# A change to a kernel

A Trainium2 kernel in Tile. Each change is traced through the code before it is run; then its result is given, and at the end why.

## The inputs

From the reference program:

~~~python
D_MODEL = 1024
BATCH = 1
SEQ = 512
DEPTH = 2
CHUNK = 64
MIX_WIDTH = D_MODEL
SSM_WIDTH = MIX_WIDTH // 2
SSM_GROUP_CH = 16
SSM_GROUPS = SSM_WIDTH // SSM_GROUP_CH
SSM_STATE = 64
DT_MIN = 1e-3
DT_MAX = 1e-1
ATTN_WIDTH = MIX_WIDTH - SSM_WIDTH
HEAD_DIM = 64
N_HEADS = ATTN_WIDTH // HEAD_DIM
Q_BLOCK = 128
IN_WIDTH = SSM_WIDTH + 3 * ATTN_WIDTH + N_HEADS
PEER_HEADS = 8
PEER_N_KEYS = 128
PEER_EXPERTS = PEER_N_KEYS * PEER_N_KEYS
PEER_TOPK = 16
PEER_QUERY_DIM = 128
PEER_HALF = PEER_QUERY_DIM // 2
PEER_BLOCK = 128
RMS_EPS = 1e-6
kernel_name = "hybrid_s5_fox_peer_trunk"
~~~

The reference program's inputs, by name, type and shape:

~~~text
x: float32 [1, 512, 1024]
norm1_g: float32 [2, 1024]
w_in: float32 [2, 1024, 2056]
ssm_lambda_re: float32 [2, 32, 64]
ssm_lambda_im: float32 [2, 32, 64]
ssm_log_dt: float32 [2, 32]
ssm_b_re: float32 [2, 32, 64, 16]
ssm_b_im: float32 [2, 32, 64, 16]
ssm_c_re: float32 [2, 32, 16, 64]
ssm_c_im: float32 [2, 32, 16, 64]
ssm_d: float32 [2, 32, 16]
ssm_w_glu: float32 [2, 512, 512]
ssm_b_glu: float32 [2, 512]
fox_b_f: float32 [2, 8]
g_ssm_out: float32 [2, 512]
g_attn_out: float32 [2, 512]
w_o: float32 [2, 1024, 1024]
norm2_g: float32 [2, 1024]
peer_w_q: float32 [2, 1024, 1024]
peer_keys: float32 [2, 8, 2, 128, 64]
peer_u: float32 [2, 16384, 1024]
peer_v: float32 [2, 16384, 1024]
norm_f: float32 [1024]
~~~

## The kernel

This version passes the check below.

~~~python
import math
from contextlib import ExitStack
import concourse.bass as bass
import concourse.tile as tile
from concourse import mybir
from concourse._compat import with_exitstack
F32 = mybir.dt.float32
F32R = mybir.dt.float32r
BF = mybir.dt.bfloat16
I32 = mybir.dt.int32
U32 = mybir.dt.uint32
AF = mybir.ActivationFunctionType
OP = mybir.AluOpType
AX = mybir.AxisListType
PSUM = bass.MemoryType.PSUM
DRAM = bass.MemoryType.DRAM
L, S, D = 2, 512, 1024
TB = S // 128
KD = D // 128
NPR = 16
NT = 384
NTB = NT // 128
NBLK = 128
NAHEAD = 96
GLAG = 2
STB, TMB = 1, 1
AHEAD = 100
EPS = 1e-6
NEG = -3.0e38
C_GS, C_GA, C_BG = 0, 4, 8
NCOL = 12
class Net:
    def __init__(s, ctx, tc, a):
        s.tc, s.nc, s.a = tc, tc.nc, a
        s.keep = ctx.enter_context(tc.tile_pool(name="keep", bufs=1))
        s.sb = s.keep
        s.dr = ctx.enter_context(tc.tile_pool(name="dr", bufs=1, space=DRAM))
        s.n = 0
        s.flip = 0
    def t(s, tag, shape, dt=F32, bufs=1):
        s.n += 1
        return s.sb.tile([128] + list(shape), dt, name=f"{tag}_{s.n}", tag=tag, bufs=bufs)
    def phase(s, name):
        net = s
        class P:
            def __enter__(self):
                net.n += 1
                self.outer = net.sb
                self.pool = net.tc.tile_pool(name=f"{name}_{net.n}", bufs=1, reuse_waits="tile")
                net.sb = self.pool.__enter__()
                return net.sb
            def __exit__(self, *e):
                net.sb = self.outer
                return self.pool.__exit__(*e)
        return P()
    def k(s, tag, shape, dt=F32, bufs=1):
        s.n += 1
        return s.keep.tile([128] + list(shape), dt, name=f"{tag}_{s.n}", tag=tag, bufs=bufs)
    def tm(s, tag, shape, dt=F32, bufs=1):
        s.n += 1
        return s.mix.tile([128] + list(shape), dt, name=f"{tag}_{s.n}", tag=tag, bufs=bufs)
    def psum(s, name):
        net = s
        class P:
            def __enter__(self):
                net.n += 1
                self.pool = net.tc.tile_pool(name=f"{name}_{net.n}", bufs=1, space=PSUM, reuse_waits="tile")
                net.ps = self.pool.__enter__()
            def __exit__(self, *e):
                return self.pool.__exit__(*e)
        return P()
    BANKS = dict(pj=4, p5=2, pt=2, pa=2, pb=6)
    def p(s, tag):
        s.n += 1
        return s.ps.tile([128, 512], F32, name=f"{tag}_{s.n}", tag=tag, bufs=s.BANKS[tag])
    def evac(s, out, in_):
        s.flip ^= 1
        if s.flip:
            s.nc.scalar.activation(out, in_, AF.Copy)
        else:
            s.nc.vector.tensor_copy(out, in_)
    def consts(s):
        nc, a = s.nc, s.a
        io = s.t("io", [128])
        nc.gpsimd.iota(io, pattern=[[1, 128]], base=0, channel_multiplier=0,
                       allow_small_or_imprecise_dtypes=True)
        rel = s.t("rel", [128])
        nc.gpsimd.iota(rel, pattern=[[1, 128]], base=0, channel_multiplier=-1,
                       allow_small_or_imprecise_dtypes=True)
        s.iota = io
        s.ident = s.t("ident", [128])
        nc.vector.tensor_scalar(s.ident, rel, 0.0, None, op0=OP.is_equal)
        s.identb = s.t("identb", [128], BF)
        nc.vector.tensor_copy(s.identb, s.ident)
        s.maskb = s.t("maskb", [128], BF)
        nc.vector.tensor_scalar(s.maskb, rel, 0.0, -1.0e30, op0=OP.is_gt, op1=OP.mult)
        s.ones = s.t("ones", [8])
        nc.vector.memset(s.ones, 1.0)
        s.half = s.t("half", [2])
        nc.vector.memset(s.half, 0.0)
        nc.vector.memset(s.half[0:64, 0:1], 1.0)
        nc.vector.memset(s.half[64:128, 1:2], 1.0)
        s.nhalf = s.t("nhalf", [2])
        nc.vector.tensor_scalar(s.nhalf, s.half, -1.0, None, op0=OP.mult)
        s.r4 = s.t("r4", [L, NPR])
        s.wi = 0
        s.cols = s.t("cols", [L, NCOL])
        nc.sync.dma_start(s.cols, a["cols"])
        s.fb = s.t("fb", [L])
        nc.sync.dma_start(s.fb[0:8], a["fox_b"])
    def load_x(s):
        s.h = s.k("h", [TB, D])
        xr = s.a["x"].rearrange("(b p) d -> p b d", p=128)
        for b in range(TB):
            s.nc.sync.dma_start(s.h[:, b], xr[:, b])
    def wload(s, src, shape):
        raw = s.k("raw", [1024], bufs=5)
        v = s.view(raw, shape)
        s.nc.sync.dma_start(v, src)
        return raw, shape
    def wsplit(s, w, pool=False):
        raw, shape = w
        hi = s.k("hi", [1024], F32R, bufs=3)
        lo = s.k("lo", [1024], F32R, bufs=3)
        eng = s.nc.gpsimd if pool else s.nc.vector
        with s.tc.high_priority(offset=AHEAD):
            s.nc.scalar.activation(hi, raw, AF.Copy)
            ins = eng.tensor_tensor(lo, raw, hi, op=OP.subtract)
        if pool:
            s.pace = ins
        return s.view(hi, shape), s.view(lo, shape)
    @staticmethod
    def view(x, shape):
        if len(shape) == 2:
            return x.rearrange("p (a b) -> p a b", a=shape[0])
        return x
    def stream(s, specs, depth=2, ahead=3):
        raws, out = {}, {}
        n = len(specs)
        def fetch(i):
            for k in range(i, min(i + ahead, n)):
                if k not in raws:
                    raws[k] = s.wload(*specs[k][:2])
            for k in range(i, min(i + depth, n)):
                if k not in out:
                    out[k] = s.wsplit(raws[k], specs[k][2] if len(specs[k]) > 2 else False)
        for i in range(n):
            fetch(i)
            yield out.pop(i)
    def mm3(s, ps, lh, ll, rh, rl, start, stop):
        mm = s.nc.tensor.matmul
        mm(ps, lh, rh, start=start, stop=False)
        mm(ps, lh, rl, start=False, stop=False)
        mm(ps, ll, rh, start=False, stop=stop)
    def rstd(s, ssq, n, width):
        nc = s.nc
        m = s.k("rs_m", [16], bufs=4)[:, :n]
        nc.vector.tensor_scalar(m, ssq, 1.0 / width, EPS, op0=OP.mult, op1=OP.add)
        q = s.k("rs_q", [16], bufs=4)[:, :n]
        nc.scalar.activation(q, m, AF.Sqrt)
        r = s.k("rs_r", [16], bufs=4)[:, :n]
        nc.vector.reciprocal(r, q)
        return r
    def norm_T(s, gain, gb, xt, xb, pt):
        nc = s.nc
        nc.scalar.dma_start(gb, bass.AP(tensor=gain.tensor, offset=gain.offset + s.l * D, ap=[[0, 128], [1, D]]))
        x1 = s.k("x1", [KD, S], F32R)
        x2 = s.k("x2", [KD, S], F32R)
        for b in range(TB):
            ts = slice(b * 128, (b + 1) * 128)
            ssq = s.k("ssq", [16], bufs=4)
            xn = s.t(xt[b % len(xt)], [D], bufs=xb)
            nc.scalar.activation(xn, s.h[:, b], AF.Square, accum_out=ssq[:, 0:1])
            r = s.rstd(ssq[:, 0:1], 1, D)
            nc.vector.scalar_tensor_tensor(xn, s.h[:, b], r, gb, op0=OP.mult, op1=OP.mult)
            for q in range(2):
                p = s.p(pt)
                for k in range(4):
                    nc.tensor.transpose(p[:, k * 128:(k + 1) * 128], xn[:, (4 * q + k) * 128:(4 * q + k + 1) * 128],
                                        s.ident)
                pk = p.rearrange("p (k t) -> p k t", k=4)
                nc.scalar.activation(x1[:, 4 * q:4 * q + 4, ts], pk, AF.Copy)
                nc.vector.tensor_tensor(x2[:, 4 * q:4 * q + 4, ts], pk, x1[:, 4 * q:4 * q + 4, ts], op=OP.subtract)
        s.x1, s.x2 = x1, x2
        return xn
    def s5_prep(s, l, engs, ptag):
        nc, a = s.nc, s.a
        v = nc.vector
        scr = s.dr.tile([128, 7, NPR, 128], F32, name=f"s5p{l}", tag=f"s5p{l}")
        s.s5p[l] = scr
        sm = s.t("psm", [64, NPR])
        idx = [0]
        def new():
            idx[0] += 1
            return sm[:, idx[0] - 1]
        lr, li, dt = new(), new(), new()
        nc.sync.dma_start(lr, a["lam_re"][l])
        nc.sync.dma_start(li, a["lam_im"][l])
        ld = a["log_dt"]
        for g in range(2):
            nc.sync.dma_start(dt[g * 64:(g + 1) * 64],
                              bass.AP(tensor=ld.tensor, offset=ld.offset + l * 2 * NPR + g,
                                      ap=[[0, 64], [2, NPR]]))
        bc = s.t("pbc", [4, NPR, 16])
        for i, n in enumerate(("b_re", "b_im", "c_re", "c_im")):
            nc.sync.dma_start(bc[:, i], a[n][l])
        dsk = s.t("pdsk", [NPR])
        for j in range(4):
            nc.sync.dma_start(dsk[32 * j:32 * j + 32], a["d_skip"][l])
        nc.scalar.activation(dt, dt, AF.Exp)
        mag, th = new(), new()
        v.tensor_mul(mag, lr, dt)
        nc.scalar.activation(mag, mag, AF.Exp)
        v.tensor_mul(th, li, dt)
        M = 12582912.0
        P1, P2 = 6.28125, 0.0019350051879882812
        P3 = 2 * math.pi - P1 - P2
        def trig(shift):
            k, r = new(), new()
            v.tensor_scalar(k, th, 1.0 / (2 * math.pi), shift / (2 * math.pi), op0=OP.mult, op1=OP.add)
            v.tensor_scalar(k, k, M, M, op0=OP.add, op1=OP.subtract)
            v.scalar_tensor_tensor(r, k, -P1, th, op0=OP.mult, op1=OP.add)
            v.scalar_tensor_tensor(r, k, -P2, r, op0=OP.mult, op1=OP.add)
            v.scalar_tensor_tensor(r, k, -P3, r, op0=OP.mult, op1=OP.add)
            if shift:
                v.tensor_scalar(r, r, shift, None, op0=OP.add)
            v.tensor_scalar(r, r, math.pi, -math.pi, op0=OP.min, op1=OP.max)
            nc.scalar.activation(r, r, AF.Sin)
            return r
        si = trig(0.0)
        co = trig(math.pi / 2)
        t1, t2 = new(), new()
        v.tensor_mul(t1, si, si)
        v.tensor_mul(t2, co, co)
        v.tensor_add(t1, t1, t2)
        v.tensor_scalar(t1, t1, -0.5, 1.5, op0=OP.mult, op1=OP.add)
        v.tensor_mul(si, si, t1)
        v.tensor_mul(co, co, t1)
        def cmul(o, x, y):
            q1, q2 = new(), new()
            v.tensor_mul(q1, x[0], y[0])
            v.tensor_mul(q2, x[1], y[1])
            v.tensor_sub(o[0], q1, q2)
            v.tensor_mul(q1, x[0], y[1])
            v.tensor_mul(q2, x[1], y[0])
            v.tensor_add(o[1], q1, q2)
            idx[0] -= 2
            return o
        a1 = (new(), new())
        v.tensor_mul(a1[0], mag, co)
        v.tensor_mul(a1[1], mag, si)
        a2 = cmul((new(), new()), a1, a1)
        a3 = cmul((new(), new()), a2, a1)
        a4 = cmul((new(), new()), a2, a2)
        v.tensor_mul(t1, mag, mag)
        v.tensor_mul(s.r4[:, l], t1, t1)
        v.tensor_mul(t1, lr, lr)
        v.tensor_mul(t2, li, li)
        v.tensor_add(t1, t1, t2)
        v.reciprocal(t2, t1)
        nr, q = new(), new()
        v.tensor_scalar(nr, a1[0], -1.0, None, op0=OP.add)
        z = (new(), new())
        v.tensor_mul(q, nr, lr)
        v.tensor_mul(t1, a1[1], li)
        v.tensor_add(q, q, t1)
        v.tensor_mul(z[0], q, t2)
        v.tensor_mul(q, a1[1], lr)
        v.tensor_mul(t1, nr, li)
        v.tensor_sub(q, q, t1)
        v.tensor_mul(z[1], q, t2)
        e1 = cmul((new(), new()), (co, si), (co, si))
        pw = [cmul((new(), new()), e1, e1)]
        for _ in range(6):
            pw.append(cmul((new(), new()), pw[-1], pw[-1]))
        for qd in range(4):
            ps = slice(4 * qd, 4 * qd + 4)
            eng = engs[qd % len(engs)]
            E = s.t("pE", [2, 4, 128])
            T = s.t("pT", [2, 4, 128])
            eng.memset(E[:, 0, :, 0:1], 1.0)
            eng.memset(E[:, 1, :, 0:1], 0.0)
            n = 1
            for cur in pw:
                bcast = [c[:, ps, None].to_broadcast([128, 4, n]) for c in cur]
                x = [E[:, i, :, 0:n] for i in range(2)]
                o = [E[:, i, :, n:2 * n] for i in range(2)]
                tt = [T[:, i, :, 0:n] for i in range(2)]
                tt2 = [T[:, i, :, 64:64 + n] for i in range(2)]
                eng.tensor_tensor(tt[0], x[0], bcast[0], op=OP.mult)
                eng.tensor_tensor(tt[1], x[1], bcast[1], op=OP.mult)
                eng.tensor_tensor(tt2[0], x[0], bcast[1], op=OP.mult)
                eng.tensor_tensor(tt2[1], x[1], bcast[0], op=OP.mult)
                eng.tensor_tensor(o[0], tt[0], tt[1], op=OP.subtract)
                eng.tensor_tensor(o[1], tt2[0], tt2[1], op=OP.add)
                n *= 2
            nc.scalar.dma_start(scr[:, 0:2, ps], E)
            W = s.t("pW", [8, 4, 16])
            Pc = s.t("pT", [2, 4, 4, 16])
            b16 = lambda x: x[:, ps, None].to_broadcast([128, 4, 16])
            y = [bc[:, i, ps] for i in range(4)]
            def cm16(o0, o1, x, y0, y1, neg=False):
                w = s.wi = (s.wi + 1) % 2
                q1, q2, q3, q4 = (W[:, 4 * w + i] for i in range(4))
                v.tensor_mul(q1, b16(x[0]), y0)
                v.tensor_mul(q2, b16(x[1]), y1)
                v.tensor_mul(q3, b16(x[0]), y1)
                v.tensor_mul(q4, b16(x[1]), y0)
                v.tensor_sub(o0, q1, q2)
                if neg:
                    v.scalar_tensor_tensor(o1, q3, -1.0, q4, op0=OP.mult, op1=OP.subtract)
                else:
                    v.tensor_add(o1, q3, q4)
            P = [s.t(f"pP{i}", [4, 4, 2, 16]) for i in range(2)]
            bb = [Pc[:, i, :, 3] for i in range(2)]
            cm16(bb[0], bb[1], z, y[0], y[1])
            for j, ap in ((2, a1), (1, a2), (0, a3)):
                cm16(Pc[:, 0, :, j], Pc[:, 1, :, j], ap, bb[0], bb[1])
            def spread(o, x, m):
                v.tensor_tensor(o.rearrange("p r j g h -> p (r j) g h"),
                                x.rearrange("p r j h -> p (r j) h")[:, :, None, :].to_broadcast([128, 4 * m, 2, 16]),
                                s.half[:, None, :, None].to_broadcast([128, 4 * m, 2, 16]), op=OP.mult)
            for i in range(2):
                spread(P[i], Pc[:, i], 4)
            Cc = s.t("pT", [2, 4, 4, 16])
            for j, ap in enumerate((a1, a2, a3, a4)):
                cm16(Cc[:, 0, :, j], Cc[:, 1, :, j], ap, y[2], y[3], True)
            W2 = s.t("pE", [2, 4, 4, 2, 16])
            for i in range(2):
                spread(W2[:, i], Cc[:, i], 4)
            nc.scalar.dma_start(scr[:, 4:6, ps], W2.rearrange("p i r a b c -> p i r (a b c)"))
            Cb = s.t("pC", [2, 4, 2, 16])
            for i in range(2):
                v.tensor_tensor(Cb[:, i], y[2 + i][:, :, None, :].to_broadcast([128, 4, 2, 16]),
                                (s.half, s.nhalf)[i][:, None, :, None].to_broadcast([128, 4, 2, 16]), op=OP.mult)
            W1 = s.t("pT", [2, 4, 128])
            for i in range(2):
                p = s.p(ptag)
                for r in range(4):
                    nc.tensor.transpose(p[:, r * 128:(r + 1) * 128],
                                        P[i][:, r].rearrange("p a b c -> p (a b c)"), s.ident)
                s.evac(W1[:, i].rearrange("p a b -> p (a b)"), p)
            nc.scalar.dma_start(scr[:, 2:4, ps], W1)
            W3 = s.t("pW3", [4, 4, 32])
            nc.gpsimd.memset(W3, 0.0)
            kp = s.p(ptag)
            kv = kp[:, 0:128].rearrange("p (r c) -> p r c", r=4)
            for r in range(4):
                for i in range(2):
                    nc.tensor.matmul(kv[:, r], P[i][:, r].rearrange("p a b c -> p (a b c)"),
                                     Cb[:, i, r].rearrange("p a b -> p (a b)"), start=(i == 0), stop=(i == 1))
            v.tensor_copy(W3[:, :, 3], kv)
            for j in (2, 1, 0):
                for jj in range(j + 1):
                    src = 32 * (3 - j + jj)
                    v.tensor_copy(W3[32 * jj:32 * jj + 32, :, j], kv[src:src + 32])
            dg = s.t("pC", [4, 32])
            for j in range(4):
                pr = slice(32 * j, 32 * j + 32)
                v.tensor_mul(dg[pr], dsk[pr, ps, None].to_broadcast([32, 4, 32]),
                             s.ident[pr, None, 32 * j:32 * j + 32].to_broadcast([32, 4, 32]))
                v.tensor_add(W3[pr, :, j], W3[pr, :, j], dg[pr])
            nc.scalar.dma_start(scr[:, 6, ps], W3.rearrange("p r a b -> p r (a b)"))
            yield
    def mixer(s):
        nc, a, l = s.nc, s.a, s.l
        v = nc.vector
        qa = [s.t(f"q{i}", [2, S]) for i in range(4)]
        ka = None
        s.norm_T(a["norm1_g"], s.t("gt", [D]), ("k0", "k1", "k2", "k3"), 1, "pj")
        x1, x2 = s.x1, s.x2
        wv = a["w_in"][l].rearrange("(k p) c -> p k c", p=128)
        specs = [(wv[:, 2 * i:2 * i + 2, 0:512], [2, 512]) for i in range(4)]
        for cb in [16] + list(range(4, 12)):
            specs.append((wv[:, :, 128 * cb:128 * cb + 128], [8, 128]))
        specs += [(wv[:, 2 * i:2 * i + 2, 1536:2048], [2, 512]) for i in range(4)]
        ws = s.stream(specs)
        un = s.t("un", [NPR, 4, 32])
        pu = [s.p("pj") for _ in range(4)]
        for i in range(4):
            wh, wl = next(ws)
            for kk in range(2):
                k = 2 * i + kk
                for j in range(4):
                    s.mm3(pu[j], x1[:, k, j::4], x2[:, k, j::4], wh[:, kk], wl[:, kk], k == 0, k == 7)
        for j in range(4):
            s.evac(un[:, :, j], pu[j].rearrange("p (r c) -> p r c", r=NPR))
        if l == 0:
            with s.phase("prep"):
                list(s.s5_prep(0, (nc.vector, nc.gpsimd), "pt"))
        gT = s.t("gt", [4, 512])
        with s.phase("s5"):
            s.s5(un, gT)
            pf = s.p("pj")
            wh, wl = next(ws)
            for k in range(KD):
                s.mm3(pf, wh[:, k], wl[:, k], x1[:, k], x2[:, k], k == 0, k == 7)
            fz = s.t("fz", [2, S])
            f0, f1 = fz[0:8, 0], fz[0:8, 1]
            v.tensor_scalar(f0, pf[0:8], s.fb[0:8, l:l + 1], None, op0=OP.add)
            nc.scalar.activation(f1, f0, AF.Abs)
            nc.scalar.activation(f1, f1, AF.Exp, scale=-1.0)
            nc.scalar.activation(f1, f1, AF.Ln, bias=1.0)
            v.scalar_tensor_tensor(f0, f0, 0.0, f1, op0=OP.min, op1=OP.subtract)
            v.tensor_tensor_scan(f1, s.ones[0:8, 0:1].to_broadcast([8, S]), f0, 0.0, op0=OP.mult, op1=OP.add)
            v.tensor_scalar(f0, f1, -1.0, None, op0=OP.mult)
            ka = [s.tm(f"k{i}", [2, S]) for i in range(4)]
            for i in range(4):
                nc.gpsimd.memset(qa[i][64:66], 1.0)
                nc.gpsimd.memset(ka[i][64:66], 1.0)
                nc.scalar.dma_start(qa[i][64:65], f1[2 * i:2 * i + 2])
                nc.scalar.dma_start(ka[i][65:66], f0[2 * i:2 * i + 2])
            for cb in range(8):
                wh, wl = next(ws)
                p = s.p("pj")
                for k in range(KD):
                    s.mm3(p, wh[:, k], wl[:, k], x1[:, k], x2[:, k], k == 0, k == 7)
                for hh in range(2):
                    hd = 2 * (cb % 4) + hh
                    src = p[64 * hh:64 * hh + 64]
                    if cb < 4:
                        nc.scalar.activation(qa[hd // 2][0:64, hd % 2], src, AF.Copy, scale=0.125)
                    else:
                        v.tensor_copy(ka[hd // 2][0:64, hd % 2], src)
            vv = s.tm("v", [TB, 512])
            pv = [s.p("pj") for _ in range(4)]
            for i in range(4):
                wh, wl = next(ws)
                for kk in range(2):
                    k = 2 * i + kk
                    for b in range(4):
                        sl = slice(b * 128, b * 128 + 128)
                        s.mm3(pv[b], x1[:, k, sl], x2[:, k, sl], wh[:, kk], wl[:, kk], k == 0, k == 7)
            for b in range(4):
                s.evac(vv[:, b], pv[b])
            s.glu(gT)
        with s.phase("att"):
            op = s.out_proj()
            s.attention(qa, ka, vv, op)
            for _ in op:
                pass
    def s5(s, un, gT):
        nc, l = s.nc, s.l
        v = nc.vector
        scr = s.s5p[l]
        for qd in range(4):
            w = s.t("s1", [7, 512], bufs=2)
            nc.sync.dma_start(w.rearrange("p c (r x) -> p c r x", r=4), scr[:, :, 4 * qd:4 * qd + 4])
            pu = s.p("p5")
            for r in range(4):
                nc.tensor.transpose(pu[:, r * 128:(r + 1) * 128],
                                    un[:, 4 * qd + r].rearrange("p a b -> p (a b)"), s.ident)
            U = s.t("u", [512], bufs=2)
            nc.scalar.activation(U, pu, AF.Copy)
            pw = [s.p("p5"), s.p("p5")]
            for r in range(4):
                sl = slice(r * 128, r * 128 + 128)
                for i in range(2):
                    nc.tensor.matmul(pw[i][:, sl], w[:, 2 + i, sl], U[:, sl], start=True, stop=True)
            co, si = w[:, 0], w[:, 1]
            st = s.t("st", [2, 512], bufs=2)
            tmp = lambda: s.t("tm", [512], bufs=2)
            t0, t1 = tmp(), tmp()
            v.tensor_mul(st[:, 0], pw[0], co)
            v.tensor_mul(t0, pw[1], si)
            v.tensor_add(st[:, 0], st[:, 0], t0)
            v.tensor_mul(st[:, 1], pw[1], co)
            v.tensor_mul(t1, pw[0], si)
            v.tensor_sub(st[:, 1], st[:, 1], t1)
            for r in range(4):
                sl = slice(r * 128, r * 128 + 128)
                d0 = s.r4[:, l, 4 * qd + r:4 * qd + r + 1].to_broadcast([128, 128])
                for i in range(2):
                    v.tensor_tensor_scan(st[:, i, sl], d0, st[:, i, sl], 0.0, op0=OP.mult, op1=OP.add)
            ss = s.t("ss", [2, 4, 132], bufs=2)
            nc.gpsimd.memset(ss[:, :, :, 0:1], 0.0)
            o = [ss[:, i, :, 1:129] for i in range(2)]
            q4 = lambda x: x.rearrange("p (r c) -> p r c", r=4)
            t0, t1 = tmp(), tmp()
            v.tensor_mul(o[0], q4(st[:, 0]), q4(co))
            v.tensor_mul(t0, st[:, 1], si)
            v.tensor_sub(o[0], o[0], q4(t0))
            v.tensor_mul(o[1], q4(st[:, 1]), q4(co))
            v.tensor_mul(t1, st[:, 0], si)
            v.tensor_add(o[1], o[1], q4(t1))
            py = s.p("pt")
            for r in range(4):
                sl = slice(r * 128, r * 128 + 128)
                nc.tensor.matmul(py[:, sl], ss[:, 0, r, 0:128], w[:, 4, sl], start=True, stop=False)
                nc.tensor.matmul(py[:, sl], ss[:, 1, r, 0:128], w[:, 5, sl], start=False, stop=False)
                nc.tensor.matmul(py[:, sl], U[:, sl], w[:, 6, sl], start=False, stop=True)
            gn = s.t("tm", [4, 128], bufs=2)
            nc.scalar.activation(gn.rearrange("p j (r c) -> p r j c", r=4),
                                 py.rearrange("p (r j c) -> p r j c", r=4, j=4), AF.Gelu_apprx_tanh)
            pg = s.p("pt")
            for j in range(4):
                nc.tensor.transpose(pg[:, j * 128:(j + 1) * 128], gn[:, j], s.ident)
            s.evac(gT[:, qd].rearrange("p (c j) -> p j c", j=4), pg.rearrange("p (j c) -> p j c", j=4))
    def glu(s, gT):
        nc, a, l = s.nc, s.a, s.l
        wg = [s.wload(a["w_glu"][l].rearrange("(k p) c -> p k c", p=128)[:, 2 * i:2 * i + 2], [2, 512])[0]
              for i in range(2)]
        sg = s.t("s1", [4, 512], bufs=2)
        for c in range(4):
            p = s.p("pt")
            for k in range(4):
                nc.tensor.matmul(p, wg[k // 2][:, (k % 2) * 512 + c * 128:(k % 2) * 512 + c * 128 + 128],
                                 gT[:, k], start=(k == 0), stop=(k == 3))
            nc.scalar.activation(sg[:, c], p, AF.Sigmoid, bias=s.cols[:, l, C_BG + c:C_BG + c + 1])
        for c in range(4):
            nc.vector.tensor_mul(gT[:, c], gT[:, c], sg[:, c])
        sq = s.t("s1", [4, 512], bufs=2)
        nc.scalar.activation(sq, gT, AF.Square)
        p = s.p("pt")
        for b in range(TB):
            for c in range(4):
                nc.tensor.matmul(p[:, 8 * b:8 * b + 8], sq[:, c, b * 128:b * 128 + 128], s.ones,
                                 start=(c == 0), stop=(c == 3))
        r = s.rstd(p[:, 0:32:8], TB, 512)
        s.r_ssm = [r[:, b:b + 1] for b in range(TB)]
        s.m1 = s.k("x1", [KD, S], F32R)
        s.m2 = s.k("x2", [KD, S], F32R)
        for c in range(4):
            g = s.cols[:, l, C_GS + c:C_GS + c + 1]
            nc.scalar.activation(s.m1[:, c], gT[:, c], AF.Copy, scale=g)
            nc.vector.scalar_tensor_tensor(s.m2[:, c], gT[:, c], g, s.m1[:, c], op0=OP.mult, op1=OP.subtract)
    def attention(s, qa, ka, vv, op):
        nc, a, l = s.nc, s.a, s.l
        v = nc.vector
        ya = s.t("ya", [4, 512])
        for hp in range(4):
            po = s.p("pt")
            for hh in range(2):
                hd = 2 * hp + hh
                PT = s.t("pt", [4, 512], bufs=2)
                for qb in range(TB):
                    kl = (qb + 1) * 128
                    qs = slice(qb * 128, kl)
                    p = s.p("pj")
                    nc.tensor.matmul(p[:, :kl], qa[hp][0:66, hh, qs], ka[hp][0:66, hh, :kl], start=True, stop=False)
                    nc.tensor.matmul(p[:, qs], s.identb, s.maskb, start=False, stop=True)
                    st = s.t("ast", [4], bufs=8)
                    v.tensor_reduce(st[:, 0:1], p[:, :kl], AX.X, OP.max, negate=True)
                    P = s.t("p", [512], bufs=6)
                    nc.scalar.activation(P[:, :kl], p[:, :kl], AF.Exp, bias=st[:, 0:1], accum_out=st[:, 1:2])
                    v.reciprocal(st[:, 2:3], st[:, 1:2])
                    v.tensor_scalar(P[:, :kl], P[:, :kl], st[:, 2:3], None, op0=OP.mult)
                    pt = s.p("p5")
                    for kb in range(qb + 1):
                        nc.tensor.transpose(pt[:, kb * 128:(kb + 1) * 128], P[:, kb * 128:(kb + 1) * 128], s.ident)
                    s.evac(PT[:, 0:qb + 1, qs], pt[:, :kl].rearrange("p (a b) -> p a b", b=128))
                o = po[64 * hh:64 * hh + 64]
                for kb in range(TB):
                    nc.tensor.matmul(o[:, kb * 128:], vv[:, kb, hd * 64:hd * 64 + 64], PT[:, kb, kb * 128:],
                                     start=(kb == 0), stop=(kb == 3))
            s.evac(ya[:, hp], po)
            next(op)
            next(op)
        sq = s.t("pt", [4, 512], bufs=2)
        nc.scalar.activation(sq, ya, AF.Square)
        p = s.p("pj")
        for b in range(TB):
            for c in range(4):
                nc.tensor.matmul(p[:, 8 * b:8 * b + 8], sq[:, c, b * 128:b * 128 + 128], s.ones,
                                 start=(c == 0), stop=(c == 3))
        r = s.rstd(p[:, 0:32:8], TB, 512)
        s.r_att = [r[:, b:b + 1] for b in range(TB)]
        for c in range(4):
            g = s.cols[:, l, C_GA + c:C_GA + c + 1]
            nc.scalar.activation(s.m1[:, 4 + c], ya[:, c], AF.Copy, scale=g)
            nc.vector.scalar_tensor_tensor(s.m2[:, 4 + c], ya[:, c], g, s.m1[:, 4 + c],
                                           op0=OP.mult, op1=OP.subtract)
    def out_proj(s):
        nc, a, l = s.nc, s.a, s.l
        wo = a["w_o"][l].rearrange("(k p) c -> p k c", p=128)
        specs = [(wo[:, 2 * i:2 * i + 2, 512 * hf:512 * hf + 512], [2, 512])
                 for grp in range(2) for hf in range(2) for i in range(2 * grp, 2 * grp + 2)]
        ws = s.stream(specs)
        for grp in range(2):
            for hf in range(2):
                w = [next(ws) for _ in range(2)]
                for b in range(TB):
                    r = (s.r_att if grp else s.r_ssm)[b]
                    po = s.p("pt")
                    for i in range(4):
                        k = 4 * grp + i
                        x = [m[:, k, 128 * b:128 * b + 128] for m in (s.m1, s.m2)]
                        s.mm3(po, x[0], x[1], w[i // 2][0][:, i % 2], w[i // 2][1][:, i % 2], i == 0, i == 3)
                    hs = s.h[:, b, 512 * hf:512 * hf + 512]
                    nc.vector.scalar_tensor_tensor(hs, po, r, hs, op0=OP.mult, op1=OP.add)
                    yield
    def route(s):
        nc, a, l = s.nc, s.a, s.l
        keys = s.t("keys", [8, 128])
        nc.sync.dma_start(keys, a["keys"][l])
        wq = a["w_q"][l].rearrange("(k p) c -> p k c", p=128)
        ws = s.stream([(wq[:, :, 128 * i:128 * i + 128], [8, 128]) for i in range(8)])
        qT = s.t("t16", [8, S], bufs=2)
        for hd in range(8):
            wh, wl = next(ws)
            p = s.p("pb")
            for k in range(KD):
                s.mm3(p, wh[:, k], wl[:, k], s.x1[:, k], s.x2[:, k], k == 0, k == 7)
            s.evac(qT[:, hd], p)
        s.idT = s.t("idt", [3, NT])
        for b in (3, 0, 1, 2):
            s.route_block(b, qT, keys)
    def route_block(s, b, qT, keys):
        nc, l = s.nc, s.l
        v = nc.vector
        sc = s.t("t8", [16, 128], bufs=2)
        s4 = sc.rearrange("p (h s) n -> p h s n", s=2)
        for hf in range(2):
            ps = [s.p("pb") for _ in range(2)]
            for q in range(4):
                hd = 4 * hf + q
                for sd in range(2):
                    pr = slice(64 * sd, 64 * sd + 64)
                    nc.tensor.matmul(ps[sd][:, q * 128:(q + 1) * 128], qT[pr, hd, b * 128:b * 128 + 128],
                                     keys[pr, hd], start=True, stop=True)
            for sd in range(2):
                nc.scalar.activation(s4[:, 4 * hf:4 * hf + 4, sd], ps[sd].rearrange("p (a b) -> p a b", a=4), AF.Copy)
        w = s.t("small", [16, 128], bufs=2)
        cut = lambda i, n: w[:, i:i + n].rearrange("p a b -> p (a b)")
        lists = lambda x: x.rearrange("p (h s k) -> p h s k", h=8, s=2)
        picks = lambda x: x.rearrange("p (h k) -> p h k", h=8)
        sides = lambda x: x.rearrange("p (s h k) -> p s h k", s=2, h=8)
        tv = lists(cut(0, 2))
        ti = lists(cut(2, 2).bitcast(U32))
        for li in range(16):
            x = sc[:, li]
            o, oi = tv[:, li // 2, li % 2], ti[:, li // 2, li % 2]
            v.max(o[:, 0:8], x)
            v.max_index(oi[:, 0:8], o[:, 0:8], x)
            v.match_replace(x, o[:, 0:8], x, NEG)
            v.max(o[:, 8:16], x)
            v.max_index(oi[:, 8:16], o[:, 8:16], x)
        tf = lists(cut(4, 2))
        v.tensor_copy(tf, ti)
        cand = s.t("cand", [8, 80])
        v.tensor_tensor(cand[:, :, 0:16], tv[:, :, 0, 0:1].to_broadcast([128, 8, 16]), tv[:, :, 1], op=OP.add)
        v.tensor_tensor(cand[:, :, 16:72].rearrange("p h (a b) -> p h a b", b=8),
                        tv[:, :, 0, 1:8, None].to_broadcast([128, 8, 7, 8]),
                        tv[:, :, 1, None, 0:8].to_broadcast([128, 8, 7, 8]), op=OP.add)
        v.tensor_tensor(cand[:, :, 72:80], tv[:, :, 0, 8:16], tv[:, :, 1, 0:1].to_broadcast([128, 8, 8]), op=OP.add)
        bv = picks(cut(6, 1))
        bi = picks(cut(7, 1).bitcast(U32))
        for hd in range(8):
            x = cand[:, hd]
            v.max(bv[:, hd, 0:8], x)
            v.max_index(bi[:, hd, 0:8], bv[:, hd, 0:8], x)
            v.match_replace(x, bv[:, hd, 0:8], x, NEG)
            v.max(bv[:, hd, 8:16], x)
            v.max_index(bi[:, hd, 8:16], bv[:, hd, 8:16], x)
        ru, cu = cut(8, 1).bitcast(U32), cut(9, 1).bitcast(U32)
        rf, cf, t1, t2 = (cut(i, 1) for i in (10, 11, 12, 13))
        biu = cut(7, 1).bitcast(U32)
        v.tensor_scalar(ru, biu, 3, None, op0=OP.logical_shift_right)
        v.tensor_scalar(cu, biu, 7, None, op0=OP.bitwise_and)
        v.tensor_copy(rf, ru)
        v.tensor_copy(cf, cu)
        v.scalar_tensor_tensor(t1, rf, 9.0, cf, op0=OP.is_equal, op1=OP.mult)
        v.tensor_scalar(t2, rf, 1.0, 8.0, op0=OP.is_equal, op1=OP.mult)
        v.tensor_sub(cf, cf, t1)
        v.tensor_add(cf, cf, t2)
        v.tensor_scalar(rf, rf, -1.0, 0.0, op0=OP.add, op1=OP.max)
        v.tensor_add(rf, rf, t1)
        ii = sides(cut(12, 2))
        for sd, pick in enumerate((picks(rf), picks(cf))):
            oh = s.t("t8", [8, 16, 16], bufs=2)
            for hd in range(8):
                v.tensor_tensor(oh[:, hd], pick[:, hd, :, None].to_broadcast([128, 16, 16]),
                                s.iota[:, None, 0:16].to_broadcast([128, 16, 16]), op=OP.is_equal)
                nc.gpsimd.tensor_tensor(oh[:, hd], oh[:, hd],
                                        tf[:, hd, sd, None, :].to_broadcast([128, 16, 16]), op=OP.mult)
            v.tensor_reduce(ii[:, sd], oh, AX.X, OP.add)
        g = s.gate if b == 3 else cut(14, 1)
        g3 = picks(g)
        v.tensor_tensor(g3, bv, bv[:, :, 0:1].to_broadcast([128, 8, 16]), op=OP.subtract)
        nc.scalar.activation(g, g, AF.Exp)
        sm = cut(15, 1).rearrange("p (a h) -> p a h", h=8)
        v.tensor_reduce(sm[:, 0], g3, AX.X, OP.add)
        v.reciprocal(sm[:, 1], sm[:, 0])
        v.tensor_tensor(g3, g3, sm[:, 1, :, None].to_broadcast([128, 8, 16]), op=OP.mult)
        i0, i1 = (ii[:, q].rearrange("p h k -> p (h k)") for q in range(2))
        if b == 3:
            fi = cut(14, 1)
            v.scalar_tensor_tensor(fi, i0, 128.0, i1, op0=OP.mult, op1=OP.add)
            if l:
                v.tensor_scalar(fi, fi, float(l * NBLK * 128), None, op0=OP.add)
            v.tensor_copy(s.idx, fi)
        else:
            p = s.p("pb")
            nc.tensor.transpose(p[:, 0:128], i0, s.ident)
            nc.tensor.transpose(p[:, 128:256], i1, s.ident)
            nc.tensor.transpose(p[:, 256:384], g, s.ident)
            ts = slice(b * 128, b * 128 + 128)
            v.tensor_copy(s.idT[:, 0:2, ts], p[:, 0:256].rearrange("p (a b) -> p a b", a=2))
            v.tensor_copy(s.idT[:, 2, ts], p[:, 256:384])
    def gates(s):
        nc = s.nc
        v = nc.vector
        gd = s.dr.tile([NT // 32, 128, 128, 32], F32, name=f"gd{s.l}", tag="gd")
        idT = s.idT
        n2 = s.t("n2", [NT])
        v.tensor_scalar(n2, idT[:, 1], -1.0, None, op0=OP.mult)
        for tg in range(NT // 32):
            stg = s.t("t16", [128, 32], bufs=2)
            for e in range(4):
                t0 = tg * 32 + e * 8
                o2 = s.t("t8", [2, 8, 128], bufs=2)
                if e % 2:
                    v.tensor_tensor(o2[:, 0], s.iota[:, None, :].to_broadcast([128, 8, 128]),
                                    idT[:, 1, t0:t0 + 8, None].to_broadcast([128, 8, 128]), op=OP.is_equal)
                else:
                    for t in range(8):
                        nc.scalar.activation(o2[:, 0, t], s.iota, AF.Abs, bias=n2[:, t0 + t:t0 + t + 1])
                    nc.scalar.activation(o2[:, 0], o2[:, 0], AF.Relu, bias=1.0, scale=-1.0)
                for t in range(8):
                    v.tensor_scalar(o2[:, 1, t], s.iota, idT[:, 0, t0 + t:t0 + t + 1], idT[:, 2, t0 + t:t0 + t + 1],
                                    op0=OP.is_equal, op1=OP.mult)
                for f in range(2):
                    p = s.p("pb")
                    for t in range(4):
                        nc.tensor.matmul(p[:, t * 128:(t + 1) * 128], o2[:, 0, 4 * f + t], o2[:, 1, 4 * f + t],
                                         start=True, stop=True)
                    s.evac(stg[:, :, e * 8 + f * 4:e * 8 + f * 4 + 4].rearrange("p i t -> p t i"),
                           p.rearrange("p (t i) -> p t i", t=4))
            nc.scalar.dma_start(gd[tg], stg)
        s.gd = gd
    def u_stage(s, w, out):
        nc = s.nc
        wh, wl = w
        p = s.p("pa")
        for k in range(KD):
            s.mm3(p[:, :NT], wh[:, k], wl[:, k], s.x1[:, k, :NT], s.x2[:, k, :NT], k == 0, k == 7)
        nc.scalar.activation(out, p[:, :NT], AF.Gelu_apprx_tanh)
    def v_stage(s, w, act, gate, first, last):
        nc = s.nc
        v = nc.vector
        c = s.t("c", [1, NT], bufs=2)
        cc = s.t("cc", [2, NT], F32R, bufs=3)
        ch, cl = cc[:, 0], cc[:, 1]
        with s.tc.high_priority(offset=AHEAD):
            v.tensor_tensor(c[:, 0].rearrange("p (g t) -> p g t", t=32), act.rearrange("p (g t) -> p g t", t=32),
                            gate, op=OP.mult)
            nc.scalar.activation(ch, c[:, 0], AF.Copy)
            v.tensor_tensor(cl, c[:, 0], ch, op=OP.subtract)
        wh, wl = w
        for tb in range(NTB):
            sl = slice(tb * 128, tb * 128 + 128)
            for x, y, e in ((ch, wh, 0), (ch, wl, 1), (cl, wh, 2)):
                for hf in range(2):
                    nc.tensor.matmul(s.pv[tb][hf], x[:, sl], y[:, 512 * hf:512 * hf + 512],
                                     start=(first and e == 0), stop=(last and e == 2))
    def gather_step(s):
        nc, a = s.nc, s.a
        k = s.gk
        s.gk += 1
        if k < 128:
            r = [s.ga.tile([128, D], F32, name=f"{n}{s.l}_{k}", tag=n, bufs=GLAG + 1) for n in ("ru", "rv")]
            off = bass.IndirectOffsetOnAxis(ap=s.idx[:, k:k + 1], axis=0)
            with s.tc.issue_after(getattr(s.pace, "ins", s.pace)):
                for o, n in zip(r, ("u_flat", "v_flat")):
                    nc.gpsimd.indirect_dma_start(out=o, out_offset=None, in_=a[n], in_offset=off)
            s.grow[k] = r
        if 0 <= k - GLAG < 128:
            s.gather_sum(k - GLAG)
    def gather_sum(s, k):
        nc = s.nc
        v = nc.vector
        ru, rv = s.grow.pop(k)
        acc = s.h[:, 3]
        c = s.ga.tile([128, 4], F32, name=f"gc{s.l}_{k}", tag="gc", bufs=4)
        v.scalar_tensor_tensor(ru, ru, 1.0, s.hn, op0=OP.mult, op1=OP.mult, accum_out=c[:, 0:1])
        nc.scalar.activation(c[:, 1:2], c[:, 0:1], AF.Gelu_apprx_tanh)
        v.tensor_tensor(c[:, 2:3], c[:, 1:2], s.gate[:, k:k + 1], op=OP.mult)
        v.scalar_tensor_tensor(acc, rv, c[:, 2:3], acc, op0=OP.mult, op1=OP.add)
    def peer(s, prep_next):
        nc, a, l = s.nc, s.a, s.l
        s.ga = s.sb
        s.gk = 0
        s.grow = {}
        s.hn = s.t("hn", [D])
        s.idx = s.t("idx", [128], I32)
        s.gate = s.t("gate", [128])
        uT, vt = a["peer_uT"][l], a["peer_v"][l]
        uspec = lambda b: (uT[b].rearrange("p k e -> p (k e)"), [8, 128], b < NAHEAD)
        vspec = lambda b: (vt[128 * b:128 * b + 128], [1024], b % 4 == 0)
        M = NAHEAD
        order = []
        done = 0
        for i in range(NBLK - M):
            order.append(("u", M + i))
            upto = (i + 1) * M // (NBLK - M)
            order += [("v", j) for j in range(done, upto)]
            done = upto
            order.append(("v", M + i))
        specs = [uspec(b) for b in range(M)] + [(uspec if kd == "u" else vspec)(b) for kd, b in order]
        with s.phase("one"):
            gb = s.ga.tile([128, D], F32, name=f"gb{l}", tag="ru", bufs=GLAG + 1)
            xn = s.norm_T(a["norm2_g"], gb, ("t8",), 2, "pb")
            nc.gpsimd.tensor_copy(s.hn, xn)
            s.route()
            s.gates()
            ws = s.stream(specs, depth=2, ahead=4)
            ad = s.dr.tile([M, 128, NT], F32, name=f"ad{l}", tag="ad")
            for b in range(M):
                o = s.t("ao", [NT], bufs=3)
                s.u_stage(next(ws), o)
                nc.scalar.dma_start(ad[b], o)
                if b % 2:
                    s.gather_step()
        with s.phase("two"):
            s.pv = [[s.p("pb") for _ in range(2)] for _ in range(NTB)]
            G, A = {}, {}
            def gate_of(b):
                key = (b // 4, b < M)
                if key not in G:
                    g = s.t("g0" if b < M else "g1", [NT // 32, 4, 32], bufs=2)
                    q = b - b % 4
                    nc.scalar.dma_start(g, s.gd[:, :, q:q + 4].rearrange("g p i t -> p g i t"))
                    G[key] = g
                return G[key][:, :, b % 4]
            def act_of(b):
                if b >= M:
                    return A.pop(b)
                if b // 4 not in A:
                    t = s.t("ar", [4, NT], bufs=2)
                    q = b - b % 4
                    nc.scalar.dma_start(t, ad[q:q + 4].rearrange("b p t -> p b t"))
                    A[b // 4] = t
                return A[b // 4][:, b % 4]
            nv = 0
            prep = iter(())
            if prep_next:
                prep = s.s5_prep(l + 1, (nc.vector,), "pa")
            for i, (kd, b) in enumerate(order):
                w = next(ws)
                if kd == "u":
                    o = s.t("au", [NT], bufs=2)
                    s.u_stage(w, o)
                    A[b] = o
                else:
                    s.v_stage(w, act_of(b), gate_of(b), nv == 0, nv == NBLK - 1)
                    nv += 1
                if i % 2:
                    s.gather_step()
                if i % (len(order) // 5) == 10:
                    next(prep, None)
            while s.gk < 128 + GLAG:
                s.gather_step()
            list(prep)
            for tb in range(NTB):
                for hf in range(2):
                    hs = s.h[:, tb, 512 * hf:512 * hf + 512]
                    nc.vector.tensor_tensor(hs, s.pv[tb][hf], hs, op=OP.add)
    def final(s):
        nc, a = s.nc, s.a
        gb = s.t("gb", [D])
        nf = a["norm_f"]
        nc.scalar.dma_start(gb, bass.AP(tensor=nf.tensor, offset=nf.offset, ap=[[0, 128], [1, D]]))
        o = a["out"].rearrange("(b p) d -> p b d", p=128)
        for b in range(TB):
            ssq = s.k("ssq", [16], bufs=4)
            xn = s.t("xo", [D], bufs=4)
            nc.scalar.activation(xn, s.h[:, b], AF.Square, accum_out=ssq[:, 0:1])
            r = s.rstd(ssq[:, 0:1], 1, D)
            nc.vector.scalar_tensor_tensor(xn, s.h[:, b], r, gb, op0=OP.mult, op1=OP.mult)
            nc.sync.dma_start(o[:, b], xn)
def build(ctx, tc, a, layers=L, parts=("mix", "peer")):
    n = Net(ctx, tc, a)
    n.consts()
    n.load_x()
    n.s5p = {}
    n.l = 0
    for l in range(layers):
        n.l = l
        if "mix" in parts:
            with n.psum("pmix"), n.phase("mix") as n.mix:
                n.mixer()
        if "peer" in parts:
            with n.psum("ppeer"), n.phase("peer"):
                n.peer(l + 1 < layers)
    with n.phase("fin"):
        n.final()
    return n
def layout(inp):
    import numpy as np
    c = np.ascontiguousarray
    f = lambda n: np.asarray(inp[n])
    o = {}
    o["x"] = c(f("x").reshape(S, D))
    w = f("w_in")
    wp = np.zeros((L, D, 2176), w.dtype)
    wp[:, :, :w.shape[2]] = w
    o["w_in"] = wp
    def col(n, k):
        return f(n).reshape(L, k, 128).transpose(2, 0, 1)
    o["cols"] = c(np.concatenate([col("g_ssm_out", 4), col("g_attn_out", 4), col("ssm_b_glu", 4)], axis=2))
    o["fox_b"] = c(f("fox_b_f").T)
    st = lambda n: c(f(n).reshape(L, 16, 2, 64).transpose(0, 2, 3, 1).reshape(L, 128, 16))
    o["lam_re"], o["lam_im"] = st("ssm_lambda_re"), st("ssm_lambda_im")
    o["log_dt"] = c(f("ssm_log_dt"))
    sb = lambda n: c(f(n).reshape(L, 16, 2, 64, 16).transpose(0, 2, 3, 1, 4).reshape(L, 128, 16, 16))
    o["b_re"], o["b_im"] = sb("ssm_b_re"), sb("ssm_b_im")
    sc = lambda n: c(f(n).reshape(L, 16, 2, 16, 64).transpose(0, 2, 4, 1, 3).reshape(L, 128, 16, 16))
    o["c_re"], o["c_im"] = sc("ssm_c_re"), sc("ssm_c_im")
    o["d_skip"] = c(f("ssm_d").reshape(L, 16, 2, 16).transpose(0, 2, 3, 1).reshape(L, 32, 16))
    o["w_glu"], o["w_o"], o["w_q"] = c(f("ssm_w_glu")), c(f("w_o")), c(f("peer_w_q"))
    o["norm1_g"], o["norm2_g"] = c(f("norm1_g")), c(f("norm2_g"))
    o["keys"] = c(f("peer_keys").transpose(0, 2, 4, 1, 3).reshape(L, 128, 8, 128))
    o["peer_u"] = c(f("peer_u"))
    o["peer_uT"] = c(f("peer_u").reshape(L, 128, 128, 8, 128).transpose(0, 1, 4, 3, 2))
    o["peer_v"] = c(f("peer_v"))
    o["norm_f"] = c(f("norm_f"))
    return o
def views(a):
    a = dict(a)
    if "peer_u" in a:
        a["u_flat"] = a["peer_u"].rearrange("l e d -> (l e) d")
        a["v_flat"] = a["peer_v"].rearrange("l e d -> (l e) d")
    return a
def kernel(**inputs):
    import numpy as _np
    import concourse.bacc as _bacc
    from concourse.bass_utils import run_bass_kernel_spmd as _run
    nc = _bacc.Bacc("TRN2", target_bir_lowering=False, num_devices=1)
    arrays, a = {}, {}
    for name, arr in layout(inputs).items():
        arrays[f"in_{name}_dram"] = arr
        a[name] = nc.dram_tensor(f"in_{name}_dram", arr.shape, mybir.dt.from_np(arr.dtype), kind="ExternalInput").ap()
    a["out"] = nc.dram_tensor("out_0_dram", (S, D), F32, kind="ExternalOutput").ap()
    with tile.TileContext(nc, schedule_with_timeline_sim=True) as tc:
        with ExitStack() as ctx:
            build(ctx, tc, views(a))
    r = _run(nc, [arrays], core_ids=[0])
    return r.results[0]["out_0_dram"].reshape(1, S, D)
~~~

## The check

Each version is built for the chip and then run in the instruction-level simulator with its race detector on. The run must end, and the outputs must be finite and agree with the reference within bounds. A version can fail by a data race, a semaphore race, a deadlock, NaN or inf, wrong values, a read of memory that it has not written, or a refusal by the build. The simulator fills memory that was never written with NaN and refuses most reads of bytes that still belong to an earlier tile. Tile gives a tile its slot at its first write; tiles of one tag take their slots in the order in which the code first writes them, while other ready work may be reordered; a deadlock over slots is found when the kernel is built.

## Change 1, to the kernel above

~~~diff
--- before.py
+++ after.py
@@ -276,8 +276,8 @@
         for qd in range(4):
             ps = slice(4 * qd, 4 * qd + 4)
             eng = engs[qd % len(engs)]
-            E = s.t("pE", [2, 4, 128])
-            T = s.t("pT", [2, 4, 128])
+            E = s.t("pE", [2, 4, 128], bufs=len(engs))
+            T = s.t("pX", [2, 4, 128], bufs=len(engs))
             eng.memset(E[:, 0, :, 0:1], 1.0)
             eng.memset(E[:, 1, :, 0:1], 0.0)
             n = 1
@@ -325,7 +325,7 @@
             Cc = s.t("pT", [2, 4, 4, 16])
             for j, ap in enumerate((a1, a2, a3, a4)):
                 cm16(Cc[:, 0, :, j], Cc[:, 1, :, j], ap, y[2], y[3], True)
-            W2 = s.t("pE", [2, 4, 4, 2, 16])
+            W2 = s.t("pT", [2, 4, 4, 2, 16])
             for i in range(2):
                 spread(W2[:, i], Cc[:, i], 4)
             nc.scalar.dma_start(scr[:, 4:6, ps], W2.rearrange("p i r a b c -> p i r (a b c)"))
@@ -385,25 +385,25 @@
                     s.mm3(pu[j], x1[:, k, j::4], x2[:, k, j::4], wh[:, kk], wl[:, kk], k == 0, k == 7)
         for j in range(4):
             s.evac(un[:, :, j], pu[j].rearrange("p (r c) -> p r c", r=NPR))
+        pf = s.p("pj")
+        wh, wl = next(ws)
+        for k in range(KD):
+            s.mm3(pf, wh[:, k], wl[:, k], x1[:, k], x2[:, k], k == 0, k == 7)
+        fz = s.t("gt", [2, S])
+        f0, f1 = fz[0:8, 0], fz[0:8, 1]
+        v.tensor_scalar(f0, pf[0:8], s.fb[0:8, l:l + 1], None, op0=OP.add)
+        nc.scalar.activation(f1, f0, AF.Abs)
+        nc.scalar.activation(f1, f1, AF.Exp, scale=-1.0)
+        nc.scalar.activation(f1, f1, AF.Ln, bias=1.0)
+        v.scalar_tensor_tensor(f0, f0, 0.0, f1, op0=OP.min, op1=OP.subtract)
+        v.tensor_tensor_scan(f1, s.ones[0:8, 0:1].to_broadcast([8, S]), f0, 0.0, op0=OP.mult, op1=OP.add)
+        v.tensor_scalar(f0, f1, -1.0, None, op0=OP.mult)
         if l == 0:
             with s.phase("prep"):
                 list(s.s5_prep(0, (nc.vector, nc.gpsimd), "pt"))
         gT = s.t("gt", [4, 512])
         with s.phase("s5"):
             s.s5(un, gT)
-            pf = s.p("pj")
-            wh, wl = next(ws)
-            for k in range(KD):
-                s.mm3(pf, wh[:, k], wl[:, k], x1[:, k], x2[:, k], k == 0, k == 7)
-            fz = s.t("fz", [2, S])
-            f0, f1 = fz[0:8, 0], fz[0:8, 1]
-            v.tensor_scalar(f0, pf[0:8], s.fb[0:8, l:l + 1], None, op0=OP.add)
-            nc.scalar.activation(f1, f0, AF.Abs)
-            nc.scalar.activation(f1, f1, AF.Exp, scale=-1.0)
-            nc.scalar.activation(f1, f1, AF.Ln, bias=1.0)
-            v.scalar_tensor_tensor(f0, f0, 0.0, f1, op0=OP.min, op1=OP.subtract)
-            v.tensor_tensor_scan(f1, s.ones[0:8, 0:1].to_broadcast([8, S]), f0, 0.0, op0=OP.mult, op1=OP.add)
-            v.tensor_scalar(f0, f1, -1.0, None, op0=OP.mult)
             ka = [s.tm(f"k{i}", [2, S]) for i in range(4)]
             for i in range(4):
                 nc.gpsimd.memset(qa[i][64:66], 1.0)
@@ -489,7 +489,7 @@
                 nc.tensor.matmul(py[:, sl], ss[:, 0, r, 0:128], w[:, 4, sl], start=True, stop=False)
                 nc.tensor.matmul(py[:, sl], ss[:, 1, r, 0:128], w[:, 5, sl], start=False, stop=False)
                 nc.tensor.matmul(py[:, sl], U[:, sl], w[:, 6, sl], start=False, stop=True)
-            gn = s.t("tm", [4, 128], bufs=2)
+            gn = s.t("gn", [4, 128])
             nc.scalar.activation(gn.rearrange("p j (r c) -> p r j c", r=4),
                                  py.rearrange("p (r j c) -> p r j c", r=4, j=4), AF.Gelu_apprx_tanh)
             pg = s.p("pt")
~~~

### Trace

1. The diff in order.
 - Hunk 1 (`s5_prep`): `E` keeps tag `pE` with `bufs=len(engs)`. `T` moves from `pT` to the new tag `pX`, also `bufs=len(engs)`.
 - Hunk 2 (`s5_prep`): `W2` moves from tag `pE` to `pT`, default bufs.
 - Hunk 3 (`mixer`): the forget-gate block (`pf`, one weight pair, `fz`, the scan) moves ahead of prep and `s5`. `fz` changes from tag `fz` in the s5 pool to `gt` in the mix pool.
 - Hunk 4 (`s5`): `gn` moves from tag `tm` (2 slots) to `gn` (1 slot).

2. Hunk 1, `E` and `T`. In layer 0 `engs` is `(nc.vector, nc.gpsimd)`, so `pE` and `pX` have 2 slots each; from `peer` it is `(nc.vector,)`, so 1 each. Trips qd=0 and qd=1 put `E` in the two pE slots; qd=2 and qd=3 each reuse a slot after the store `nc.scalar.dma_start(scr[:, 0:2, ps], E)` of the trip that held it. Does `E` need something of `T`'s slot? They are separate tags now, and `T` is read only by the subtract and add into `o`. In the first doubling `tt` at column 0 and `tt2` at column 64 are written before they are read, and with n=64 the ranges 0:64 and 64:128 stay disjoint. Operands are SBUF on VectorE or GpSimd, which is legal. This closes.

3. Hunk 2. Which tiles now carry `pT`, in order of first write per trip? `Pc` [2,4,4,16], `Cc` [2,4,4,16], `W2` [2,4,4,2,16], `W1` [2,4,128]. Each is requested through `s.t(tag, shape, dt=F32, bufs=1)` with no bufs argument, so all four share one slot of 4096 bytes.

4. Handovers on that slot at qd=0. `Pc` is written by `cm16(bb[0], bb[1], ...)` and the three-trip loop; its last readers are `spread(P[i], Pc[:, i], 4)`, which write `pP0` and `pP1`. Does `Cc`'s first writer read `Pc`? No: `cm16(Cc[:, 0, :, j], Cc[:, 1, :, j], ap, y[2], y[3], True)` reads `ap`, `bc` and `W`. So `Pc` is released first and `Cc` takes the slot. That handover closes.

5. Next handover, `Cc` to `W2`. The first write of `W2` is in
 `for i in range(2): spread(W2[:, i], Cc[:, i], 4)`.
 Inside, `v.tensor_tensor(o.rearrange(...), x.rearrange(...)...` has `o` = `W2[:, 0]` and `x` = `Cc[:, 0]`. At i=0 this one instruction writes `W2` and reads `Cc`. `W2` gets its slot at this write, and the only `pT` slot belongs to `Cc`. `Cc` is released only after all its accessors, which include this instruction and the i=1 spread reading `Cc[:, 1]`. The instruction therefore waits for a release that waits for the instruction.

6. Can reordering break it? Other ready work may go first, but no order places the reader of `Cc` before the writer of `W2`, as they are the same instruction. Is there a second slot? `bufs=len(engs)` was added only to `pE` and `pX`. Does layer 0 run this? `if l == 0:` with `list(s.s5_prep(0, ...))` runs it at qd=0. Layer 1's prep in `peer` has the same four names and one slot. In the version before, `W2` was in `pE`, whose owner `E` was already stored, so the cycle did not exist. This is a slot deadlock on every schedule.

7. Hunk 3, `fz` in `gt`. Order of the tag in the mix pool: gain `gt` [D], then `fz` [2,512], then `gT` [4,512], one slot of 8192 bytes. The gain is last read in `norm_T`, so `fz` can enter. `gT` is first written by `s.evac(gT[:, qd]...)` in `s5`, while `fz` is last read by the copies `nc.scalar.dma_start(qa[i][64:65], f1...)` and `ka[i][65:66]`, which the code places after `s5`. Is that a second cycle? The DMAs need `f0`, `f1`, the memsets of `qa` and `ka`, and slots `k0`..`k3`, whose earlier owners are the `xn` tiles of `norm_T`. None of these needs `gT`, so they can be scheduled ahead of the blocked evac. The lines show no cycle here.

8. Rest of hunk 3. `pf` follows four `pu` tiles in `pj` with 4 banks; it takes the bank of one of them after that one's evac. The weight order is unchanged: specs 0 to 3, then `cb` 16, so `next(ws)` still yields column block 16, and the eight further blocks follow. `f0` holds the sum before `Abs` reads it. The values stay the same.

9. Hunk 4. `gn` is fully written by the Gelu (4 x 128 columns) before the transposes read it; the next trip's `gn` waits for those transposes, which depend only on `pt` banks and `ident`. The single slot closes.

10. Space where it is tight. Phase two of layer 0, before the tiles are padded to 32 bytes: keep 97560, peer pool 29760, c/cc/g0/g1/ar/au 3072+9216+24576+12288+3072 = 52224, prep 4096+4096+64+4096+4096+4096+2048+4096+1024+2048 = 29760. The sum is 209304, against about 208 KiB = 212992 in the Trainium skill's page on SBUF. More than 3 KiB remain, so it fits. The s5 phase loses 4096 (`fz`) and gains 2048 (`gn`), so it shrinks.

11. Weighing. Only step 5 fails, and it is independent of the schedule: `spread(W2[:, 0], Cc[:, 0], 4)` needs two live `pT` tiles with one slot. The forecast is that the build finds a deadlock over slots in the first trip of layer 0's prep, before any value is computed.

Verdict before the run: it deadlocks (chance of passing: 3 in 100).

### Result

The version deadlocked.

~~~text
DeadlockException: Deadlock detected!
Tile pW3_107_775 (needed by I-776, InstMemset from kernel.py::345) is waiting for a slot of tag 'pW3' of pool 'prep_76' (bufs=1); all of that tag's slots are held by pW3_92_624.
Tile pC_94_642 (needed by I-643, InstTensorTensor from kernel.py::360) is waiting for a slot of tag 'pC' of pool 'prep_76' (bufs=1); all of that tag's slots are held by pC_88_607.
Tile pT_87_603 (needed by I-604, InstTensorTensor from kernel.py::320) is waiting for a slot of tag 'pT' of pool 'prep_76' (bufs=1); all of that tag's slots are held by pT_86_578.
Tile pt_93_626 (needed by I-627, InstMatmult from kernel.py::350) is waiting for a slot of tag 'pt' of pool 'pmix_13' (bufs=2); all of that tag's slots are held by pt_90_611, pt_91_617.
Tile pW_112_850 (needed by I-854, InstTensorTensor from kernel.py::305) is waiting for a slot of tag 'pW' of pool 'prep_76' (bufs=1); all of that tag's slots are held by pW_97_699.
Tile hi_383_2294 (needed by I-2296, InstActivation from kernel.py::127) is waiting for a slot of tag 'hi' of pool 'keep' (bufs=3); all of that tag's slots are held by hi_301_1982, hi_303_1986, hi_306_1992.
Tile pj_282_1917 (needed by I-1918, InstMatmult from kernel.py::540) is waiting for a slot of tag 'pj' of pool 'pmix_13' (bufs=4); all of that tag's slots are held by pj_265_1858, pj_269_1870, pj_273_1883, pj_277_1897.
Tile raw_432_2513 (needed by I-2514, InstDMACopy from kernel.py::119) is waiting for a slot of tag 'raw' of pool 'keep' (bufs=5); all of that tag's slots are held by raw_247_1783, raw_248_1785, raw_305_1990, raw_382_2292, raw_385_2298.
If the tiles on a line above must be live at the same time, raise bufs= for their tag or give some of them another tag.
  line 934, in kernel: with tile.TileContext(nc, schedule_with_timeline_sim=True) as tc:
~~~

## Trying a fix

Step 5 found it: pT_87_603 is W2, held off by Cc, pT_86_578, at I-604. The pC, pt and pW3 waits fit the stalled trip behind it. Cc needs another slot; tag pW3 already has 2048 bytes, and W2 stays out of pE.

~~~diff
--- before.py
+++ after.py
@@ -323,5 +323,5 @@
             for i in range(2):
                 spread(P[i], Pc[:, i], 4)
-            Cc = s.t("pT", [2, 4, 4, 16])
+            Cc = s.t("pW3", [2, 4, 4, 16])
             for j, ap in enumerate((a1, a2, a3, a4)):
                 cm16(Cc[:, 0, :, j], Cc[:, 1, :, j], ap, y[2], y[3], True)
~~~

W2 now follows Pc in pT, and its first write reads Cc from pW3. W3's memset reads no Cc and follows both spreads; the next trip's Cc waits only for W3's store, which needs nothing of that trip. Both tiles take 2048 bytes, so the total stays at 209304 of about 208 KiB. The remaining risks are that tight space and fz sharing gt with gT; the message lists no wait on gt. Chance of passing: 86 in 100.

The patched version passed the check.

The run confirms that the slot cycle is gone and that no second fault shows; the patched version was not run on a chip. The patch cures the fault and leaves the change in place, but gives up an overlap: `W3`'s memset now waits for both spreads of `Cc`, and the next trip's `Cc` for `W3`'s store. A tag of its own for `Cc` would avoid both waits for 2048 more bytes, bringing step 10's sum to 211352.

## Why change 1 failed

The rule is that a tile takes its slot at its first write, while the slot's owner keeps it until its last use is done; an instruction that makes the first write and also uses the owner can never be placed in a tag with one slot. Here `s.t` supplies that one slot through its default `bufs=1`. Before the change `W2` followed `E` in `pE`, and the spread that first writes `W2` reads nothing of `E`, so the two tags kept `Cc` readable while `W2` was written.

On a chip. The build stops while the instructions are being ordered, so no program exists and nothing reaches a chip.

The trace in hindsight. Step 5 decided it, and step 6 rightly found that no reordering helps. Recounted, the 97560, 29760, 52224 and 29760 bytes of step 10 add to 209304. Step 7 asked whether `fz` in `gt` makes a second cycle; the patched version keeps that placement and the moved forget-gate block and passes, so in this build it is no deadlock. It also keeps `gn` with one slot and `pX` and `pE` with `bufs=len(engs)`, which agrees with steps 2 and 9, though no run tested those hunks alone.

To carry over. When a tile is moved to another tag, check whether the instruction that first writes it reads a tile of that same tag; with one slot such an instruction waits for its own completion. More generally, with one slot no use of the tile that owns the slot may depend on the first write of the tile that waits for it.
